# A change to a kernel

A Trainium2 kernel in raw Bass. Each change is traced through the code before it is run; then its result is given, and at the end why.

## The inputs

From the reference program:

~~~python
D_MODEL = 2048
BATCH = 1
SEQ = 256
DEPTH = 1
PLE_DIM = 256
MIX_WIDTH = D_MODEL
LRU_WIDTH = MIX_WIDTH // 2
LRU_BLOCKS = 16
LRU_BLOCK_DIM = LRU_WIDTH // LRU_BLOCKS
CONV_WIDTH = 4
LRU_C = 8.0
HEAD_DIM = 64
N_HEADS = (MIX_WIDTH - LRU_WIDTH) // HEAD_DIM
N_KV = 4
HEADS_PER_KV = N_HEADS // N_KV
KV_W = N_KV * HEAD_DIM
CMP_LEN = 32
CMP_STRIDE = 16
CMP_HIDDEN = 256
SEL_BLOCK = 64
N_SELECT = 16
N_LOCAL_FORCED = 2
WINDOW = 512
Q_BLOCK = 128
SEL_Q_CHUNK = 32
N_BUCKETS = 32
MAX_DISTANCE = 128
D_FF = 4 * D_MODEL
NORM_EPS = 1e-6
NEG_INF = -1e30
FORCE_SCORE = 1e4
IN_SIZES = (LRU_WIDTH, LRU_WIDTH, N_HEADS * HEAD_DIM, KV_W, KV_W, KV_W, KV_W, KV_W, KV_W, 3 * N_HEADS)
IN_DIM = sum(IN_SIZES)
SPLIT_POINTS = tuple(int(v) for v in np.cumsum(IN_SIZES)[:-1])
DEPTH_2 = 2
CTX_LEN = 256
GRID_W = 64
D_MIX = D_MODEL
ATT_WIDTH = D_MIX // 2
POOL_WIDTH = D_MIX // 4
CONV_WIDTH_2 = D_MIX - ATT_WIDTH - POOL_WIDTH
ATT_HEADS = 8
ATT_HD = ATT_WIDTH // (2 * ATT_HEADS)
def setup_inputs(seed=0):
    out = dict(first_inputs(seed))
    for name, value in second_inputs(seed + 1).items():
        if name != "x":
            out[name + "_2"] = value
    return out
def setup_inputs(seed=0):
    import zlib
    import numpy as np
    out = dict(_drawn_inputs(seed))
    spreads = {}
    factors = {'lru_ba': 8.0,
     'lru_bx': 8.0,
     'cmp_pe_k': 5.624,
     'b_mod_2': 5.995,
     'norm_g_2': 6.825,
     'lambda_q1_2': 8.0,
     'lambda_k1_2': 7.837,
     'lambda_q2_2': 64.0,
     'lambda_k2_2': 64.0,
     'subln_g_2': 22.844,
     'pool_scale_2': 8.0,
     'b_dw_2': 55.855,
     'conv_ln_g_2': 39.476,
     'conv_ln_b_2': 64.0}
    for name, (base, spread) in spreads.items():
        noise = np.random.default_rng([zlib.crc32(name.encode()), seed]).standard_normal(out[name].shape)
        drawn = base * np.exp(spread * noise) if base else spread * noise
        out[name] = jnp.asarray(drawn.astype(out[name].dtype))
    for name, factor in factors.items():
        out[name] = (out[name] * factor).astype(out[name].dtype)
    return out
~~~

## The kernel

This version passes the check below. Parts that the changes do not touch are left out, as marked.

~~~python
from contextlib import ExitStack
import numpy as np
import concourse.bass as bass
from concourse import mybir
F32 = mybir.dt.float32
F32R = mybir.dt.float32r
ALU = mybir.AluOpType
ACT = mybir.ActivationFunctionType
AX = mybir.AxisListType
P = 128
SEQ = 256
TB = SEQ // P
D = 2048
KT = D // P
CH = 512
UK = 4
UPC = KT // UK
# ... lines 18 to 74 left out
def build(nc, I, out):
    ctx = ExitStack()
    with ctx:
# ... lines 78 to 112 left out
        with region(0) as st:
            h = sb("h", [P, TB, D], F32, st)
            raw = sb("raw", [P, UPC, UK, CH], F32, st)
            ax_hi = sb("ax_hi", [P, KT, SEQ], F32R, st)
            ax_lo = sb("ax_lo", [P, KT, SEQ], F32R, st)
# ... lines 118 to 128 left out
        AX_END = HB + 4 * UPC * UK * CH + 2 * 4 * KT * SEQ
# ... lines 130 to 139 left out
        with region(AY) as st:
# ... lines 141 to 148 left out
            with ExitStack() as st2_:
# ... lines 150 to 153 left out
                thT = sb("thT", [P, 8, SEQ], F32, st2_)
# ... lines 155 to 163 left out
            zsc = sb("zsc", [P, 2, TB, CH], F32, st)
# ... lines 165 to 173 left out
        hi_half = HB + 4 * UPC * UK * CH + 4 * 8 * SEQ
# ... lines 175 to 239 left out
        W0, W1 = Work(0, HB + 4 * UPC * UK * CH, ax_hi, ax_lo), Work(1, AY, ay_hi, ay_lo)
# ... lines 241 to 323 left out
        PREPS = [
            dict(name="mix1", src=h, kt=KT, rms=True, late=True, mat=eye, xn=h, junk=yb[:, 2], hi=ax_hi, lo=ax_lo, off=0, tmp=None,
                 scale=lambda k: colmix[:, k:k + 1], shift=None, units=0),
            dict(name="m2_01", src=h, kt=KT, rms=True, mat=eye, xn=h, junk=thT[:, :, :].rearrange("p j t -> p (j t)"),
                 hi=ay_hi, lo=ay_lo, off=0, tmp=qT[:, :, :].rearrange("p (a k) t -> p a k t", k=2),
                 scale=lambda k: modc[:, 0, 1, 1, k:k + 1], shift=lambda k: modc[:, 0, 1, 0, k:k + 1], units=0),
            dict(name="nsa", src=o1, kt=8, rms=True, mat=flip,
                 xn=qT[:, :, :].rearrange("p (b a) t -> p b (a t)", b=TB), hi=ax_hi, lo=ax_lo, off=8,
                 tmp=None,
                 scale=lambda k: cols[:, C_GNSA + k:C_GNSA + k + 1], shift=None, units=0),
            dict(name="mlp", src=h, kt=KT, rms=False, mat=eye, xn=h, hi=ax_hi, lo=ax_lo, off=0, tmp=None,
# ... lines 335 to 341 left out
        for sm in (1, 0):
            PREPS.append(dict(
                name=f"m2_1{sm}", src=(h, xa)[sm], kt=KT, rms=True, mat=eye, xn=xa,
                junk=(zst[:, 0].rearrange("p a b -> p (a b)"), W1.e[:, :, :, :].rearrange("p a b c -> p (a b c)"))[sm],
                hi=(ax_hi, ay_hi)[sm], lo=(ax_lo, ay_lo)[sm], off=0, tmp=tmp,
                scale=lambda k, sm=sm: modc[:, 1, sm, 1, k:k + 1], shift=lambda k, sm=sm: modc[:, 1, sm, 0, k:k + 1], units=0))
        t, nr, nt = 0, 0, 0
        for pr in PREPS:
            pr["t0"], pr["r0"], pr["n0"] = t, nr, nt
# ... lines 351 to 353 left out
        PR = {pr["name"]: pr for pr in PREPS}
        def group(name, g):
            return PR[name], g, PR[name]["t0"] + g
        def steps(name):
            return range(PR[name]["kt"] // 2)
        class Unit:
            def __init__(self, ph, i, u, r, s, p, a):
# ... lines 361 to 363 left out
                self.slot, self.landed = r % UPC, 16 * (r // UPC + (2 if r % UPC == 1 else 1))
        def laid(order):
            out_, done, s_, p_, a_ = [], {}, 0, 0, -2
            for r_, name in enumerate(order):
# ... lines 368 to 370 left out
                if ph.split and k % UPC == 0:
                    a_ += 2
                out_.append(Unit(ph, k // UPC, k % UPC, r_, s_ if ph.split else None, None if ph.split else p_, a_))
# ... lines 374 to 395 left out
        PR["m2_00"]["units"], PR["m2_11"]["units"], PR["m2_10"]["units"] = GATE[-1].s + 1, X0[-1].s + 1, O0[-1].s + 1
# ... lines 397 to 400 left out
        def chunk(xs, i):
            return xs[UPC * i:UPC * i + UPC]
# ... lines 403 to 427 left out
        raw_in = [sem(f"raw_in{i}") for i in range(UPC)]
# ... lines 429 to 431 left out
        half_done, half_out = sem("half_done"), sem("half_out")
# ... lines 433 to 437 left out
        t_psum, t_tmp, a_hi, a_lo = sem("t_psum"), sem("t_tmp"), sem("a_hi"), sem("a_lo")
# ... lines 439 to 471 left out
        def ev(name):
            if name not in one_shot:
                one_shot[name] = sem(name)
            return one_shot[name]
        for n in ("x_in0", "x_in1", "x_in2", "vec_T", "vec_cols", "cvec_ready", "bias_out", "lam_dot", "lam_exp",
# ... lines 477 to 479 left out
                  "lru_q", "lru_sqrt", "lru_y", "lru_ysq", "lru_ss", "lru_rms", "lru_yn", "lru_hi",
# ... lines 481 to 508 left out
        vec(C_PEK, rows(I["cmp_pe_k"][0].rearrange("k n -> (k n)")))
        vec(C_PEV, rows(I["cmp_pe_v"][0].rearrange("k n -> (k n)")))
        for l in range(2):
            vec(C_DW + P * l, rows(I["w_dw_2"][l].rearrange("k n -> (k n)")))
        small.append((relb[0:32, :], I["rel_bias"]))
        assert len(small) == N_VEC, len(small)
        x_rows = I["x"][0].rearrange("(b p) n -> p b n", p=P)
        @block.sync
        def _(sp):
            sp.dma_start(eye[:, :], I["k_eye"]).then_inc(ev("x_in0"), 16)
            sp.dma_start(h[:, :, 0:CH], x_rows[:, :, 0:CH]).then_inc(ev("x_in0"), 16)
            for n, x in enumerate(HAND):
                if n == 1:
                    sp.wait_ge(ev("x_in0"), 48)
                    sp.dma_start(h[:, :, CH:2 * CH], x_rows[:, :, CH:2 * CH]).then_inc(ev("x_in1"), 16)
                    sp.wait_ge(raw_in[1], 16)
                    sp.wait_ge(raw_in[0], 16)
                if n == 2:
                    sp.dma_start(h[:, :, 2 * CH:D], x_rows[:, :, 2 * CH:D]).then_inc(ev("x_in2"), 16)
                if n == UPC:
                    sp.wait_ge(ones_set, 2)
                    for dst, src in small[8:]:
                        sp.dma_start(dst, src).then_inc(const_in, 16)
                if n >= UPC:
                    prev = HAND[n - UPC]
                    if prev.s is not None:
                        sp.wait_ge(lo_ready, 2 * prev.s + 2)
                    else:
                        sp.wait_ge(plain_used, prev.p + 1)
                if n == 0:
                    for kh in range(2):
                        ks = slice(2 * kh, 2 * kh + 2)
                        sp.dma_start(raw[:, 0, ks], x.ph.w[:, ks, wcols(x.ph, x.col)]).then_inc(raw_in[1 - kh], 16)
                elif x.ph.kind == "cmp":
                    src = I["cmp_w1_k" if x.u < 2 else "cmp_w1_v"][0].rearrange("(k p) n -> p k n", p=P)
                    sp.dma_start(raw[:, x.slot].rearrange("p a b -> p (a b)").rearrange("p (k n) -> p k n", n=256),
                                 src[:, 8 * (x.u % 2):8 * (x.u % 2) + 8, :]).then_inc(raw_in[x.slot], 16)
                elif x.ph.name == "in1g":
                    sp.dma_start(used(raw[:, x.slot], x).rearrange("p (k n) -> p k n", n=GATES), x.ph.w[:, :, wcols(x.ph, 0)])\
                      .then_inc(raw_in[x.slot], 16)
                elif x.ph.kind == "pp":
                    sp.dma_start(raw[:, x.slot, 0:2, :], I["ple_proj"][0].rearrange("(k p) n -> p k n", p=P)[
                        :, :, x.u * CH:x.u * CH + CH]).then_inc(raw_in[x.slot], 16)
                elif x.ph.kind == "modb":
                    l, col = MODB[x.i]
                    sp.dma_start(raw[:, x.slot], w_mod[l][:, UK * x.u:UK * x.u + UK, col * CH:col * CH + CH])\
                      .then_inc(raw_in[x.slot], 16)
                elif x.ph.name == "mlp":
                    q, j = x.i // 8, x.i % 8
                    if j < 4:
                        src = w_up[:, UK * x.u:UK * x.u + UK, q * D + j * CH:q * D + j * CH + CH]
                    else:
                        src = w_down[:, q * KT + UK * x.u:q * KT + UK * x.u + UK, (j - 4) * CH:(j - 3) * CH]
                    sp.dma_start(raw[:, x.slot], src).then_inc(raw_in[x.slot], 16)
                else:
                    sp.dma_start(raw[:, x.slot], x.ph.w[:, UK * x.k:UK * x.k + UK, wcols(x.ph, x.col)])\
                      .then_inc(raw_in[x.slot], 16)
            for n, (b, c_) in enumerate(((0, slice(0, CH)), (0, slice(CH, 3 * CH)), (0, slice(3 * CH, D)), (1, slice(3 * CH, D)))):
                sp.wait_ge(ev("fin_ready"), n + 1)
                sp.dma_start(out[0, b * P:b * P + P, c_], h[:, b, c_]).then_inc(ev("out_done"), 16)
            sp.wait_ge(ev("out_done"), 16 * 5)
        @block.tensor
        def _(pe):
            mm = nc.tensor.matmul
            def prep(name, groups=None):
                for g in groups or steps(name):
                    pr, g, n = group(name, g)
                    if pr["rms"] and g == 0 and "late" not in pr:
                        pe.wait_ge(xn_ready, 2 * pr["r0"] + 2)
                    if n >= 4:
                        pe.wait_ge(a_lo, n - 3)
                    for k in range(2):
                        for b in range(TB):
                            src = pr["xn"][:, b, (2 * g + k) * P:(2 * g + k) * P + P]
                            dst = ps[:, 4 + n % 4, (k * TB + b) * P:(k * TB + b + 1) * P]
                            if pr["mat"] is eye:
                                ins = nc.tensor.transpose(dst, src, eye[:, :])
                            else:
                                ins = mm(dst, src, flip[:, :], start=True, stop=True)
# ... lines 588 to 594 stand in the diff
                    if b == 0:
                        pe.wait_ge(lo_ready, 2 * x.s + kh + 1)
                    if x.u == 0 and a >= 3 and kh == 0:
                        pe.wait_ge(half_out, a - 2)
                    if i == 2 and middle is not None:
                        middle()
                    tt = slice(b * P, b * P + P)
                    dst = ps[:, bank, :]
                    for k in range(2 * kh, 2 * kh + 2):
                        kk, nth = UK * x.k + k, UK * x.u + k
                        mm(dst, hi_[:, kk, tt], whi[:, x.s % 2, k, :], start=(nth == 0), stop=False)
                        mm(dst, hi_[:, kk, tt], wlo[:, x.s % 2, k, :], start=False, stop=False)
                        ins = mm(dst, lo_[:, kk, tt], whi[:, x.s % 2, k, :], start=False, stop=(nth == KT - 1))
                    if x.u == UPC - 1 and (b, kh) == (0, 1):
                        ins.then_inc(half_done, 1)
                    if b == 1:
                        ins.then_inc(unit_used, 1)
            def gates_unit(x, A):
                pe.wait_ge(lo_ready, 2 * x.s + 2)
                pe.wait_ge(half_out, x.a - 1)
                hi_, lo_ = A
                w = GATES
                dst = ps[0:w, half(x, 0)[1], 0:SEQ]
                wh, wl = used(whi[:, x.s % 2], x), used(wlo[:, x.s % 2], x)
                for k in range(KT):
                    c_ = slice(k * w, k * w + w)
                    one = mm(dst, wh[:, c_], hi_[:, k, :], start=(k == 0), stop=False)
                    mm(dst, wh[:, c_], lo_[:, k, :], start=False, stop=False)
                    ins = mm(dst, wl[:, c_], hi_[:, k, :], start=False, stop=(k == KT - 1))
                one.then_inc(half_done, 1)
                ins.then_inc(unit_used, 2)
            def mod_products(y, bank):
                pe.wait_ge(raw_in[y.slot], y.landed)
                for k in range(UK):
                    ins = mm(ps[32 * k:32 * k + 32, bank, :], cvec[:, UK * y.u + k, :], raw[:, y.slot, k],
                             start=(y.u == 0), stop=(y.u == UPC - 1))
                ins.then_inc(plain_used, 1)
            def mod_columns(modp, bank):
                for j in range(4):
                    ins = mm(ps[:, bank, 2 * j:2 * j + 2], modp[:, j * P:j * P + P], sel[:, :], start=True, stop=True)
                ins.then_inc(ev("modc_sum"), 1)
            AX_, AY_ = (ax_hi, ax_lo), (ay_hi, ay_lo)
            pe.wait_ge(ev("x_in0"), 48)
            nc.tensor.transpose(ps[:, 3, 0:KT], vmix[:, :], eye[0:KT, 0:KT]).then_inc(ev("vec_T"), 1)
            prep("mix1", range(0, 2))
            def vectors():
                yield 0
                pe.wait_ge(ev("x_in2"), 16)
                prep("mix1", range(4, 8))
                yield 1
                pe.wait_ge(const_in, 16 * N_VEC)
                pe.wait_ge(ev("vec_cols"), 1)
                for v in range(VEC_TILES):
                    dst = ps[:, 3, v * P:v * P + P] if v < 4 else ps[:, 2, 0:P]
                    ins = nc.tensor.transpose(dst, vrows[:, v, :], eye[:, :])
                ins.then_inc(ev("vec_T"), 1)
                yield 3
                pe.wait_ge(ev("vec_cols"), 3)
                yield 5
                pe.wait_ge(ev("h_in"), 16 * N_CONST)
                mm(ps[0:16, 6, :], relb[:, :], onehot[:, :], start=True, stop=True).then_inc(ev("vec_T"), 1)
            def lru():
                for src, chunks, slot in ((zu, 2, 9), (zg, 4, 17)):
                    yield slot
                    pe.wait_ge(ev("vec_cols"), 4)
                    pe.wait_ge(half_out, 2 * chunks)
                    for j in range(8):
                        for b in range(TB):
                            ins = nc.tensor.transpose(ps[:, 4 + j // 2, ((j % 2) * TB + b) * P:((j % 2) * TB + b + 1) * P],
                                                      src[:, b, j * P:j * P + P], eye[:, :])
                    ins.then_inc(ev("lru_T"), 1)
                for hf in range(2):
                    yield 18 + 2 * hf
                    if hf == 0:
                        pe.wait_ge(ev("gT_ready"), 1)
                        pe.wait_ge(ev("lru_w"), 64)
                    else:
                        pe.wait_ge(ev("lru_sig"), 8)
                    pe.wait_ge(ev("xc_ready"), hf + 1)
                    for w, b0 in ((wabd, 4), (wxbd, 6)):
                        for j in range(4):
                            ins = mm(ps[:, b0 + j // 2, (j % 2) * SEQ:(j % 2) * SEQ + SEQ], w[:, 4 * hf + j, :],
                                     xc[:, 4 * hf + j, :], start=True, stop=True)
                        ins.then_inc(ev("lru_gates"), 1)
                yield 30
                pe.wait_ge(ones_set, 3)
                pe.wait_ge(ev("lru_sig"), 16)
                for j in range(8):
                    if j % 4 == 0:
                        pe.wait_ge(ev("lru_ysq"), j // 4 + 1)
                    ins = mm(ps[:, 4, 0:SEQ], ones[:, :], aT[:, j, :], start=(j == 0), stop=(j == 7))
                ins.then_inc(ev("lru_ss"), 1)
                yield 34
                pe.wait_ge(ev("lru_rms"), 1)
                prep("m2_01", range(0, 2))
                yield 35
                prep("m2_01", range(2, 4))
                yield 36
                prep("m2_01", range(4, 8))
            early, beside = Beside(vectors()), Beside(lru())
            for n, x in enumerate(IN1):
                if n < UPC:
                    pe.wait_ge(a_lo, PR["mix1"]["t0"] + 2 * (n + 1))
                done = [m_ for m_, at in enumerate(MOD0_AT) if n == at[3] + 1]
                def total():
                    pe.wait_ge(ev("modp_in"), done[0] + 1)
                    mod_columns(modp_a, 3)
                def second():
                    pe.wait_ge(ev("x_in1"), 16)
                    prep("mix1", range(2, 4))
                if x.ph.name == "in1g":
                    gates_unit(x, AX_)
                else:
                    hand_unit(x, AX_, total if done else second if n == 0 else None)
                early(n)
                for m_, at in enumerate(MOD0_AT):
                    for y in MOD0[4 * m_ + at.index(n):4 * m_ + at.index(n) + at.count(n)] if n in at else []:
                        if y.p == 0:
                            pe.wait_ge(ev("cvec_ready"), 1)
                        elif y.u == 0:
                            pe.wait_ge(ev("modc_set"), y.i)
                        mod_products(y, 3)
                beside(n)
            def nsa():
# ... lines 719 to 725 stand in the diff
                for j in range(8):
                    for b in range(TB):
                        ins = mm(ps[:, 3 + j // 2, ((j % 2) * TB + b) * P:((j % 2) * TB + b + 1) * P],
                                 zq[:, b, j * P:j * P + P], flip[:, :], start=True, stop=True)
                ins.then_inc(ev("nsa_qT"), 1)
                for half_ in range(2):
                    yield 1 + half_
                    if half_ == 0:
                        pe.wait_ge(ev("zgt_in"), 1)
                        for b in range(TB):
                            ins = mm(ps[:, 7, b * GATES:b * GATES + GATES], flip[:, :], zgt[:, b, :], start=True, stop=True)
                        ins.then_inc(ev("nsa_gr"), 1)
                        pe.wait_ge(ev("nsa_qc"), 1)
                        pe.wait_ge(ev("nsa_dup"), 8)
                        pe.wait_ge(ev("nsa_dup2"), 8)
                    else:
                        pe.wait_ge(ev("nsa_kc"), 1)
                    for j in range(8):
                        for b in range(TB):
                            ins = nc.tensor.transpose(
                                ps[:, 3 + j // 2, ((j % 2) * TB + b) * P:((j % 2) * TB + b + 1) * P],
                                kdup[b][:, 8 * half_ + j].rearrange("p a b -> p (a b)"), eye[:, :])
                    ins.then_inc(ev("nsa_kT"), 1)
                for x in CMP:
                    yield 4 + 2 * x.u
                    if x.u == 0:
                        pe.wait_ge(ev("blk_ready"), 4)
                        pe.wait_ge(ev("nsa_kc"), 2)
                    pe.wait_ge(raw_in[x.slot], x.landed)
                    w1 = raw[:, x.slot].rearrange("p a b -> p (a b)").rearrange("p (k n) -> p k n", n=256)
                    kv = x.u // 2
                    for hh in range(2):
                        for m_ in range(8):
                            ins = mm(ps[:, 3 + 2 * kv + hh, 0:60], w1[:, m_, hh * P:hh * P + P], blk[:, kv, 8 * (x.u % 2) + m_, :],
                                     start=(x.u % 2 == 0 and m_ == 0), stop=(x.u % 2 == 1 and m_ == 7))
                    ins.then_inc(plain_used, 1)
                yield 11
                pe.wait_ge(ev("nsa_gs"), 1)
                pe.wait_ge(ev("cmp_g"), 1)
                pe.wait_ge(ev("nsa_w2"), 48)
                for hh in range(2):
                    mm(ps[:, 7, 0:60], w2k[:, hh].rearrange("p a b -> p (a b)"), hg[:, 0, hh, :], start=(hh == 0), stop=(hh == 1))
                for g in range(4):
                    for hh in range(2):
                        ins = mm(ps[0:NCMP, 7, 64 + g * 64:128 + g * 64], hg[:, 1, hh, g * NCMP:g * NCMP + NCMP], w2v[:, hh, :],
                                 start=(hh == 0), stop=(hh == 1))
                ins.then_inc(ev("cmp_o"), 1)
                for n in range(len(BATCH) + 3):
                    yield 12 + n
                    if n == 0:
                        pe.wait_ge(ev("cmp_c"), 1)
                    if n < len(BATCH):
                        att, g, tb = BATCH[n]
                        if n >= 1:
                            pe.wait_ge(ev("S_sc"), n)
                        nk = NCMP if att == 0 else P * (tb + 1)
                        for r_ in range(4):
                            hd = 4 * g + r_
                            e = 64 * (hd % 2)
                            lq = qT[e:e + 64, hd // 2, tb * P:tb * P + P]
                            if att == 0:
                                rk = kcT[e:e + 64, g * NCMP:(g + 1) * NCMP]
                            else:
                                rk = kT[e:e + 64, (8 if att == 1 else 12) + g, 0:nk]
                            dst = ps[:, 3 + r_ % 2, (r_ // 2) * nk:(r_ // 2 + 1) * nk]
                            ins = mm(dst, lq, rk, start=True, stop=True)
                        ins.then_inc(ev("S_psum"), 1)
                    if n >= 3:
                        b_ = n - 3
                        att, g, tb = BATCH[b_]
                        nkb = 1 if att == 0 else tb + 1
                        pe.wait_ge(ev("S_PT"), b_ + 1)
                        if b_ >= 1:
                            pe.wait_ge(ev("S_o"), b_)
                        for r_ in range(4):
                            for kb in range(nkb):
                                if att == 0:
                                    lp, rv = PT[0:NCMP, r_, :], vcs[:, g, :]
# ... lines 804 to 827 left out
            for n, x in enumerate(CTX0[0:48]):
                if n < UPC:
                    pe.wait_ge(a_lo, PR["m2_01"]["t0"] + 2 * (n + 1))
                hand_unit(x, AY_)
                beside(n)
            for x in OUT1:
                if x.i == 0 and x.u >= 2:
                    pe.wait_ge(a_lo, PR["nsa"]["t0"] + 2 * (x.u - 1))
# ... lines 836 to 967 left out
            for n, x in enumerate(MLP):
# ... lines 969 to 971 left out
                if x.i == 0:
                    pe.wait_ge(a_lo, PR["mlp"]["t0"] + 2 * (x.u + 1))
# ... lines 974 to 1144 left out
            for n, x in enumerate(REST):
# ... lines 1146 to 1152 left out
                for name, n0 in (("ple", N_GATE), ("m2_00", N_X0), ("m2_11", N_CTX1), ("m2_10", N_X1)):
                    if n0 <= n < n0 + UPC:
                        pe.wait_ge(a_lo, PR[name]["t0"] + 2 * (n - n0 + 1))
                if x in O0[0:UPC] + O1[0:UPC]:
                    pe.wait_ge(ev("yT_lo"), 7 * (x in O1) + (7 if x.u == UPC - 1 else 5))
# ... lines 1158 to 1171 left out
        def _(act):
            A = nc.scalar.activation
            link = Chain(act, sem("act_order"))
            def norm(name, rows_=range(TB)):
                pr = PR[name]
# ... lines 1177 to 1184 left out
            def prep(name, groups=None):
                for g in groups or steps(name):
# ... lines 1187 to 1200 left out
                    act.wait_ge(t_tmp, n - pr["t0"] + pr["n0"] + 1)
# ... lines 1202 to 1237 left out
            halves = [slice(0, 4), slice(4, 8)]
            def lru():
# ... lines 1240 to 1256 left out
                for hf in range(2):
# ... lines 1258 to 1261 left out
                    for dst, f, cb in ((aT, ACT.Exp, 5), (thT, ACT.Tanh, 6)):
                        for j in range(4 * hf, 4 * hf + 4):
                            A(dst[:, j, :], rT[:, j, :], f, scale=spt[:, cb, j:j + 1]).then_inc(ev("lru_exp"), 1)
                for hf, hs in enumerate(halves):
                    yield 24 + hf
                    act.wait_ge(ev("lru_q"), hf + 1)
                    A(thT[:, hs, :], thT[:, hs, :], ACT.Sqrt).then_inc(ev("lru_sqrt"), 1)
                for hf, hs in enumerate(halves):
                    yield 27 + 2 * hf
                    act.wait_ge(ev("lru_y"), hf + 1)
                    A(aT[:, hs, :], xc[:, hs, :], ACT.Square).then_inc(ev("lru_ysq"), 1)
# ... lines 1273 to 1277 left out
                prep("m2_01", range(0, 2))
                yield 35
                prep("m2_01", range(2, 4))
                yield 36
                prep("m2_01", range(4, 8))
            def early():
# ... lines 1284 to 1296 left out
                norm("m2_01")
# ... lines 1298 to 1316 left out
            def nsa():
# ... lines 1318 to 1323 left out
                for hs in halves:
                    A(ax_hi[:, hs, :], thT[:, hs, :], ACT.Copy).then_inc(ev("lru_hi"), 1)
# ... lines 1326 to 1404 left out
            def context():
# ... lines 1406 to 1408 left out
                for n in range(5, 128):
# ... lines 1410 to 1479 left out
                    if n == 112:
                        act.wait_ge(ev("c_poolo"), 2)
                        A(ax_hi[:, 8:12, :], cgpr[:, :, :], ACT.Copy).then_inc(ev("e_hi"), 1)
                        act.wait_ge(ev("c_y"), 2)
                        A(ax_hi[:, 12:16, :], cgcT[:, :, :], ACT.Copy).then_inc(ev("e_hi"), 1)
                    if n in (113, 117):
                        act.wait_ge(ev("d_yT"), (n - 109) // 4)
                        for i in range(2):
                            hd = n - 113 + 2 * i
                            A(ax_hi[:, hd:hd + 2, :], pair(6 + i), ACT.Copy, scale=csub[:, 0:1]).then_inc(ev("e_hi"), 1)
# ... lines 1490 to 1670 left out
        def _(dve):
            V = nc.vector
            link = Chain(dve, sem("dve_order"))
            def norm(name, rows_=range(TB)):
                pr = PR[name]
# ... lines 1676 to 1681 left out
            def prep(name, groups=None):
                for g in groups or steps(name):
                    pr, g, n = group(name, g)
                    if pr["tmp"] is None:
# ... lines 1686 to 1688 left out
                        if pr["scale"] is None:
                            ins = V.tensor_tensor(pr["lo"][:, k:k + 2, :], src, f32v(pr["hi"][:, k:k + 2, :]), ALU.subtract)
                        else:
                            for k_ in range(2):
                                ins = V.scalar_tensor_tensor(out=pr["lo"][:, k + k_, :], in0=src[:, k_], scalar=pr["scale"](2 * g + k_),
                                                             in1=f32v(pr["hi"][:, k + k_, :]), op0=ALU.mult, op1=ALU.subtract)
                        ins.then_inc(a_lo, 1)
                        continue
                    dve.wait_ge(t_psum, n + 1)
                    if n >= 4:
                        dve.wait_ge(a_lo, n - 3)
# ... lines 1700 to 1706 left out
                    ins.then_inc(t_tmp, 1)
            def hand_low(x):
                for kh in range(2):
                    dve.wait_ge(hi_ready, 2 * x.s + kh + 1)
                    V.tensor_tensor(part(wlo[:, x.s % 2], x, kh), part(raw[:, x.slot], x, kh), f32v(part(whi[:, x.s % 2], x, kh)),
                                    ALU.subtract).then_inc(lo_ready, 1)
# ... lines 1713 to 1730 left out
            halves = [slice(0, 4), slice(4, 8)]
            def lru():
                yield 5
                dve.wait_ge(a_lo, PR["mix1"]["t0"] + 8)
# ... lines 1735 to 1761 left out
                link(V.tensor_scalar(spt[:, 3, :], spt[:, 3, :], 1.0, None, ALU.subtract))
# ... lines 1763 to 1772 left out
                for hf, hs in enumerate(halves):
                    yield 20 + hf
                    dve.wait_ge(ev("lru_sig"), 8 * hf + 8)
                    ins = V.tensor_tensor(igT[:, hs, :], igT[:, hs, :], xc[:, hs, :], ALU.mult)
                link(ins)
                for hf, hs in enumerate(halves):
                    yield 23 + hf
                    dve.wait_ge(ev("lru_exp"), 8 * hf + 8)
                    link(V.tensor_tensor(rT[:, hs, :], aT[:, hs, :], aT[:, hs, :], ALU.mult))
                    V.scalar_tensor_tensor(out=thT[:, hs, :], in0=rT[:, hs, :], scalar=1.0, in1=thT[:, hs, :],
# ... lines 1783 to 1785 left out
                for hf, hs in enumerate(halves):
                    yield 25 + 2 * hf
                    dve.wait_ge(ev("lru_sqrt"), hf + 1)
                    link(V.tensor_tensor(thT[:, hs, :], thT[:, hs, :], igT[:, hs, :], ALU.mult))
                    for j in range(4 * hf, 4 * hf + 4):
                        ins = V.tensor_tensor_scan(rT[:, j, :], aT[:, j, :], thT[:, j, :], 0.0, ALU.mult, ALU.add)
                    link(ins)
                    yield 26 + 2 * hf
                    V.tensor_tensor(xc[:, hs, :], rT[:, hs, :], gT[:, hs, :], ALU.mult).then_inc(ev("lru_y"), 1)
# ... lines 1795 to 1798 left out
                for j in range(8):
                    if j % 4 == 0:
                        yield 32 + j // 4
                    V.scalar_tensor_tensor(out=thT[:, j, :], in0=xc[:, j, :], scalar=cols[:, C_GLRU + j:C_GLRU + j + 1],
                                           in1=rsb[:, :], op0=ALU.mult, op1=ALU.mult).then_inc(ev("lru_yn"), 1)
                for first in (0, 2, 4):
                    yield 34 + first // 2
                    for g in range(first, first + 2 if first < 4 else 8):
                        dve.wait_ge(ev("modc_set"), 5 + g // 2)
                        prep("m2_01", [g])
            def keep(j):
                for b in range(TB):
                    a = 2 * j + b
                    dve.wait_ge(unit_used, 8 * j + 8) if b else dve.wait_ge(half_done, j + 1)
                    V.tensor_scalar(kept(j)[:, b], ps[:, a % 3, :], rinv[:, 5, b:b + 1], None, ALU.mult).then_inc(half_out, 1)
            def early():
                yield 1
                for b in range(TB):
                    dve.wait_ge(rms_ready, b + 1)
                    V.reciprocal(rinv[:, 5, b:b + 1], stat[:, 2 + b:3 + b]).then_inc(xn_ready, 1)
                dve.wait_ge(xn_ready, 2)
                dve.wait_ge(ev("vec_T"), 2)
                V.tensor_copy(cols[:, 0:512], ps[:, 3, :]).then_inc(ev("vec_cols"), 1)
                V.tensor_copy(cols[:, 512:640], ps[:, 2, 0:P]).then_inc(ev("vec_cols"), 1)
                yield 6
                dve.wait_ge(ev("vec_T"), 3)
                V.tensor_copy(crow[:, :], ps[0:16, 6, :]).then_inc(ev("vec_cols"), 1)
                dve.wait_ge(ev("h_in"), 16 * N_CONST)
                link(V.tensor_tensor(lamt[:, :, :, :], lamr[:, :, 0:4:2, :], lamr[:, :, 1:4:2, :], ALU.mult))
                V.tensor_reduce(lams[:, :, :], lamt[:, :, :, :], AX.X, ALU.add).then_inc(ev("lam_dot"), 1)
                yield 7
                norm("m2_01")
                yield 10
                dve.wait_ge(ev("lam_exp"), 1)
                link(V.tensor_tensor(lamc[:, :], lams[:, :, 0], lams[:, :, 1], ALU.subtract))
                for l in range(2):
                    V.tensor_scalar(lamc[:, l:l + 1], lamc[:, l:l + 1], LAM_INIT[l], None, ALU.add)
            def mod_set(l, m_, count):
                bm = cols[:, C_BMOD + 48 * l:C_BMOD + 48 * l + 2 * KT]
                dve.wait_ge(ev("modc_sum"), count)
                k0 = 4 * (m_ % 4)
                for sm in range(2):
                    col = ps[:, 3, sm:8:2]
                    if m_ < 4:
                        ins = V.tensor_tensor(modc[:, l, sm, 0, k0:k0 + 4], col, bm[:, k0:k0 + 4], ALU.add)
                    else:
                        link(V.scalar_tensor_tensor(out=modc[:, l, sm, 1, k0:k0 + 4], in0=col, scalar=1.0,
                                                    in1=bm[:, KT + k0:KT + k0 + 4], op0=ALU.add, op1=ALU.add))
                        ins = V.tensor_tensor(modc[:, l, sm, 1, k0:k0 + 4], modc[:, l, sm, 1, k0:k0 + 4],
                                              cols[:, C_NG2 + KT * l + k0:C_NG2 + KT * l + k0 + 4], ALU.mult)
                ins.then_inc(ev("modc_set"), 1)
            def mod_columns():
                for m_ in range(MODSS):
                    yield MOD0_AT[m_][3] + 1
                    mod_set(0, m_, m_ + 1)
            steps_ = [Beside(early()), Beside(mod_columns()), Beside(lru())]
            for n, x in enumerate((IN1 + CTX0[0:2])[2:]):
                if n >= 3 and n % 4 == 3:
                    keep(n // 4)
                if x is CTX0[1]:
                    dve.wait_ge(unit_used, 2 * IN1[-1].s + 2)
                    V.tensor_copy(zgT, ps[0:GATES, half(IN1[-1], 0)[1], 0:SEQ]).then_inc(half_out, TB)
                hand_low(x)
                for beside in steps_:
                    beside(n)
            def nsa():
                yield 0
                dve.wait_ge(ev("nsa_gr"), 1)
                for b in range(TB):
                    ins = V.tensor_scalar(zgt[:, b, :], ps[:, 7, b * GATES:b * GATES + GATES], rinv[:, 5, b:b + 1], None, ALU.mult)
                ins.then_inc(ev("zgt_in"), 1)
                for b in range(TB):
                    for i, src in enumerate((0, 1, 2, 4)):
                        V.tensor_copy(kdup[b][:, 4 * i:4 * i + 4, 1, :], zkv[:, b, src].rearrange("p (g d) -> p g d", d=64))\
                            .then_inc(ev("nsa_dup2"), 1)
                dve.wait_ge(ev("nsa_qT"), 1)
                dve.wait_ge(a_lo, PR["m2_01"]["t0"] + 8)
                V.tensor_copy(qT[:, :, :].rearrange("p (a b) t -> p a (b t)", b=2), ps[:, 3:7, :]).then_inc(ev("nsa_qc"), 1)
                for half_ in range(2):
                    yield 1 + half_
# ... lines 1879 to 1889 stand in the diff
                            for e in range(2):
                                rows = slice(64 * e, 64 * e + 64)
                                kt_ = kT[rows, 4 * kv:4 * kv + 4, e:SEQ]
                                src = bass.AP(kt_.tensor, kt_.offset, [list(kt_.ap[0]), [2, 16], [SEQ, 4], [16, NCMP]])
                                cb = (C_PEK, C_PEV)[kv]
                                pe_ = cols[rows, cb:cb + 16].unsqueeze(2).unsqueeze(3).broadcast_to([64, 16, 4, NCMP])
                                V.tensor_tensor(blk[rows, kv].rearrange("p m (g n) -> p m g n", g=4), src, pe_, ALU.add)\
                                    .then_inc(ev("blk_ready"), 1)
                yield 11
                dve.wait_ge(ev("cmp_o"), 1)
                link(V.tensor_copy(kcT[:, :], ps[:, 7, 0:60]))
                V.tensor_copy(vcs[:, :, :], ps[0:NCMP, 7, 64:320].rearrange("p (g n) -> p g n", g=4)).then_inc(ev("cmp_c"), 1)
                for n in range(len(BATCH) + 3):
                    yield 12 + n
                    if n < len(BATCH):
                        att, g, tb = BATCH[n]
                        dve.wait_ge(ev("S_psum"), n + 1)
                        if n % 6 == 0:
                            dve.wait_ge(ev("nsa_G"), 32 if n < 12 else 16 * (g + 1))
                        if n >= 3:
                            dve.wait_ge(ev("S_T"), n - 2)
                        nk = NCMP if att == 0 else P * (tb + 1)
                        u0, step = (159 - P * tb, 16) if att == 0 else (P - P * tb, 1)
                        for e in range(2):
                            bias = G[:, g % 2, e:4:2, u0:u0 + step * (nk - 1) + 1:step]
                            ins = V.scalar_tensor_tensor(
                                out=sc[n % 3][:, e:4:2, 0:nk],
                                in0=ps[:, 3 + e, 0:2 * nk].rearrange("p (r n) -> p r n", r=2),
                                scalar=0.125, in1=bias, op0=ALU.mult, op1=ALU.add)
                        ins.then_inc(ev("S_sc"), 1)
                        dve.wait_ge(ev("S_sc"), n + 1)
                        V.tensor_reduce(sst[:, n % 4, 0, :], sc[n % 3][:, :, 0:nk], AX.X, ALU.max, negate=True)\
                            .then_inc(ev("S_max"), 1)
                    if n >= 3:
                        b_ = n - 3
                        att, g, tb = BATCH[b_]
                        dve.wait_ge(ev("S_exp"), b_ + 1)
                        link(V.reciprocal(sst[:, b_ % 4, 2, :], sst[:, b_ % 4, 1, :]))
                        gt = gsig[:, tb, 12 * g + att:12 * g + 12:3]
                        if att == 0:
                            link(V.scalar_tensor_tensor(out=sst[:, b_ % 4, 3, :], in0=sst[:, b_ % 4, 2, :],
                                                        scalar=anyc[:, tb:tb + 1], in1=gt, op0=ALU.mult, op1=ALU.mult))
                        else:
                            link(V.tensor_tensor(sst[:, b_ % 4, 3, :], sst[:, b_ % 4, 2, :], gt, ALU.mult))
                        dve.wait_ge(ev("S_pv"), b_ + 1)
                        if b_:
                            dve.wait_ge(ev("S_o"), b_)
                        for r_ in range(4):
                            oc = o1[:, tb, (4 * g + r_) * 64:(4 * g + r_) * 64 + 64]
                            pv = ps[:, 7, r_ * 64:r_ * 64 + 64]
                            w = sst[:, b_ % 4, 3, r_:r_ + 1]
                            if att == 0:
                                ins = V.tensor_scalar(oc, pv, w, None, ALU.mult)
                            else:
                                ins = V.scalar_tensor_tensor(out=oc, in0=pv, scalar=w, in1=oc, op0=ALU.mult, op1=ALU.add)
                        ins.then_inc(ev("S_o"), 1)
                yield 12 + len(BATCH) + 4
                norm("nsa")
                yield 12 + len(BATCH) + 6
                prep("nsa")
            def evacuated(xs, i, b):
                x = chunk(xs, i)
                dve.wait_ge(unit_used, 2 * x[3].s + 2) if b else dve.wait_ge(half_done, x[0].a // 2 + 1)
                return ps[:, half(x[0], b)[1], :]
            def to_memory(xs, i):
                zi = i
                if zi >= 2:
                    dve.wait_ge(z_out[zi % 2], 16 * (zi // 2))
                for b in range(TB):
                    stage_ = zsc[:, zi % 2, b] if xs is CTX0 else zst[:, zi % 2, b]
                    V.tensor_copy(stage_, evacuated(xs, i, b)).then_inc(half_out, 1)
            beside = Beside(nsa())
            for n, x in enumerate((CTX0[0:48] + OUT1[0:2])[2:]):
                if n % 4 == 3:
                    to_memory(CTX0, n // 4)
                hand_low(x)
                beside(n)
            def gained(i):
# ... lines 1968 to 1998 left out
            def hT_part(c):
                dve.wait_ge(hT_hi, c + 1)
                V.tensor_tensor(ay_lo[:, UK * (c % 4):UK * (c % 4) + UK, :].rearrange("p (a b) c -> p a (b c)", b=2), ps[:, 4:6, :],
                                f32v(ay_hi[:, UK * (c % 4):UK * (c % 4) + UK, :]).rearrange("p (a b) c -> p a (b c)", b=2),
                                ALU.subtract).then_inc(hT_lo, 1)
# ... lines 2004 to 2026 left out
            def context():
                for n in range(128):
# ... lines 2029 to 2044 left out
                    if n - 2 in S_CTX:
# ... lines 2046 to 2051 left out
                        V.scalar_tensor_tensor(out=ce[:, 0, :], in0=ce[:, 1, :], scalar=cst[:, s_, 6:7],
                                               in1=ce[:, 0, :], op0=ALU.mult, op1=ALU.subtract).then_inc(ev("d_a"), 1)
# ... lines 2054 to 2059 left out
                    if n == 85:
# ... lines 2061 to 2064 left out
                        V.tensor_tensor(cbv[:, :, :], cbv[:, :, :], cln[:, 0, :].unsqueeze(1).broadcast_to([P, 4, SEQ]),
                                        ALU.subtract).then_inc(ev("e_mu"), 1)
# ... lines 2067 to 2088 left out
                    if n == 113:
                        for i, t_ in enumerate((cgpr, cgcT)):
                            dve.wait_ge(ev("e_hi"), i + 1)
                            V.tensor_tensor(ax_lo[:, 8 + 4 * i:12 + 4 * i, :], t_[:, :, :], f32v(ax_hi[:, 8 + 4 * i:12 + 4 * i, :]),
                                            ALU.subtract).then_inc(ev("e_lo"), 1)
                    if n in (114, 118):
                        for i in range(2):
                            hd = n - 114 + 2 * i
                            dve.wait_ge(ev("e_hi"), 3 + hd // 2)
                            V.scalar_tensor_tensor(out=ax_lo[:, hd:hd + 2, :], in0=ps[:, 6 + i, :].rearrange("p (g t) -> p g t", g=2),
                                                   scalar=csub[:, 0:1], in1=f32v(ax_hi[:, hd:hd + 2, :]),
                                                   op0=ALU.mult, op1=ALU.subtract).then_inc(ev("e_lo"), 1)
# ... lines 2101 to 2150 left out
            def mixing(l, W, xs):
# ... lines 2152 to 2161 left out
                def heads_low(i):
                    for m_ in range(2):
                        dve.wait_ge(ev("y_hi"), at["y_hi"] + 4 + 2 * i + m_)
                        hd = 4 * i + 2 * m_
                        V.scalar_tensor_tensor(out=W.lo[:, hd:hd + 2, :],
                                               in0=ps[:, (5, 3)[i] + m_, :].rearrange("p (g t) -> p g t", g=2),
                                               scalar=subcol[:, 0:1], in1=f32v(W.hi[:, hd:hd + 2, :]),
                                               op0=ALU.mult, op1=ALU.subtract).then_inc(ev("yT_lo"), 1)
                for n in range(54):
                    yield n
                    if n - 1 in S_AT:
# ... lines 2173 to 2178 left out
                        V.scalar_tensor_tensor(out=W.e[:, j % 2, 0, :], in0=W.e[:, j % 2, 1, :], scalar=stx[:, s_, 6:7],
                                               in1=W.e[:, j % 2, 0, :], op0=ALU.mult, op1=ALU.subtract).then_inc(ev("d_a"), 1)
# ... lines 2181 to 2201 left out
                    if n == 42:
                        dve.wait_ge(ev("c_s1"), at["c_s1"] + 1)
                        link(V.tensor_scalar(W.ln[:, 0, :], ps[:, 7, 0:SEQ], 1.0 / 512, None, ALU.mult))
                        V.tensor_tensor(bvx[:, :, :], bvx[:, :, :], W.ln[:, 0, :].unsqueeze(1).broadcast_to([P, 4, SEQ]),
                                        ALU.subtract).then_inc(ev("c_mu"), 1)
# ... lines 2207 to 2214 left out
                    if n == 48:
# ... lines 2216 to 2220 left out
                        V.tensor_tensor(W.lo[:, 8:12, :], gpr[:, :, :], f32v(W.hi[:, 8:12, :]), ALU.subtract).then_inc(ev("yT_lo"), 1)
# ... lines 2222 to 2228 left out
                    if n in (49, 50):
                        i = n - 49
                        dve.wait_ge(ev("y_hi"), at["y_hi"] + 2 + i)
                        V.tensor_tensor(W.lo[:, 12 + 2 * i:14 + 2 * i, :], W.gcT[:, 2 * i:2 * i + 2, :],
                                        f32v(W.hi[:, 12 + 2 * i:14 + 2 * i, :]), ALU.subtract).then_inc(ev("yT_lo"), 1)
# ... lines 2234 to 2312 left out
        def _(pool):
# ... lines 2314 to 2316 left out
            def prep(name, groups=None):
                for g in groups or steps(name):
# ... lines 2319 to 2321 left out
                    nc.gpsimd.tensor_tensor(pr["lo"][:, k:k + 2, :], pr["tmp"][:, n % 4], f32v(pr["hi"][:, k:k + 2, :]),
                                            ALU.subtract).then_inc(a_lo, 1)
# ... lines 2324 to 2343 left out
            prep("m2_01")
# ... lines 2345 to 2362 left out
            pool.wait_ge(a_lo, PR["mlp"]["t0"] + 8)
# ... lines 2364 to 2375 left out
            def window_sums():
# ... lines 2377 to 2388 left out
                TT(cd[:, :, :], cd[:, :, :], cup[:, :, 8:8 + SEQ], ALU.subtract).then_inc(ev("c_pool"), 1)
# ... lines 2390 to 2468 left out
            pool.wait_ge(a_lo, PR["m2_00"]["t0"] + 8)
            dma(kcr[:, :, :], z2v[:, :, 1024:2048]).then_inc(ev("kv_in"), 16)
            dma(vcr[:, :, :], z2v[:, :, 2048:3072]).then_inc(ev("kv_in"), 16)
            def mixing(l, W, xs):
# ... lines 2473 to 2496 left out
                TT(W.d[:, :, :], W.d[:, :, :], up[:, :, 8:8 + SEQ], ALU.subtract).then_inc(ev("c_pool"), 1)
# ... lines 2498 to 2569 left out
~~~

## The check

Each version is built for the chip and then run in the instruction-level simulator with its race detector on. The run must end, and the outputs must be finite and agree with the reference within bounds. A version can fail by a data race, a semaphore race, a deadlock, NaN or inf, wrong values, a read of memory that it has not written, or a refusal by the build. The simulator fills memory that was never written with NaN and refuses most reads of bytes that still belong to an earlier tile.

## Change 1, to the kernel above

~~~diff
--- before.py
+++ after.py
@@ -588,7 +588,7 @@
                     ins.then_inc(t_psum, 1)
             def hand_unit(x, A, middle=None):
                 hi_, lo_ = A
-                by_rows = x.u == UPC - 1
+                by_rows = x.u in (0, UPC - 1) and x.s > 0
                 for i in range(2 * TB):
                     b, kh = (i // 2, i % 2) if by_rows else (i % 2, i // 2)
                     a, bank = half(x, b)
@@ -719,7 +719,7 @@
                 yield 0
                 pe.wait_ge(half_out, 20)
                 pe.wait_ge(ev("modc_set"), MODSS)
-                pe.wait_ge(a_lo, PR["m2_01"]["t0"] + 8)
+                pe.wait_ge(t_tmp, PR["m2_01"]["n0"] + 8)
                 for b in range(TB):
                     ins = nc.tensor.transpose(ps[:, 7, b * GATES:b * GATES + GATES], zgT[:, b * P:b * P + P], eye[0:GATES, 0:GATES])
                 ins.then_inc(ev("nsa_gr"), 1)
@@ -1879,11 +1879,15 @@
                     dve.wait_ge(ev("nsa_kT"), half_ + 1)
                     if half_ == 0:
                         dve.wait_ge(t_psum, PR["m2_01"]["t0"] + 8)
+                    if half_ == 1:
+                        dve.wait_ge(ev("lru_hi"), 2)
+                        link(V.tensor_tensor(ax_lo[:, halves[1], :], thT[:, halves[1], :], f32v(ax_hi[:, halves[1], :]), ALU.subtract))
+                        yield 3
                     V.tensor_copy(kT[:, 8 * half_:8 * half_ + 8, :].rearrange("p (a b) t -> p a (b t)", b=2),
                                   ps[:, 3:7, :]).then_inc(ev("nsa_kc"), 1)
-                    hs = halves[half_]
-                    dve.wait_ge(ev("lru_hi"), half_ + 1)
-                    link(V.tensor_tensor(ax_lo[:, hs, :], thT[:, hs, :], f32v(ax_hi[:, hs, :]), ALU.subtract))
+                    if half_ == 0:
+                        dve.wait_ge(ev("lru_hi"), 1)
+                        link(V.tensor_tensor(ax_lo[:, halves[0], :], thT[:, halves[0], :], f32v(ax_hi[:, halves[0], :]), ALU.subtract))
                     if half_ == 0:
                         dve.wait_ge(ev("nsa_kc"), 1)
                         for kv in range(2):
~~~

### Trace

1. The hunks, in order.
 - Hunk 1: PE `hand_unit` takes row order for `x.u` 0 as well as 3, when `x.s > 0`. It touches banks from `half(x, b)` and `lo_ready`, `half_out`, `half_done`, `unit_used`, plus the place of `middle()`.
 - Hunk 2: PE `nsa` step 0 waits on `t_tmp` at `n0 + 8` instead of `a_lo` at `t0 + 8`. It guards writes to banks 3 to 7.
 - Hunk 3: in the DVE `nsa`, the half 1 `ax_lo` subtraction precedes the half 1 `kT` copy, and that copy (`nsa_kc` 2) moves from step 2 to step 3.

2. Hunk 1, trip order. For u=0, s>0 the trips are (b,kh) = (0,0), (0,1), (1,0), (1,1); before they were (0,0), (1,0), (0,1), (1,1).
 - Is every operand still awaited? `if b == 0: pe.wait_ge(lo_ready, 2 * x.s + kh + 1)` runs at trips 0 and 1, so both weight halves are ready before row 1 reads them.
 - `half_out` is awaited at `kh == 0`, which is still the first matmul of each row. `start=(nth == 0)` also falls there, at k=0.
 - Unit s=0 keeps the old order, so `second()` on `x_in1` does not move. A u=3 unit always has s of at least 3, so `x.s > 0` takes nothing from it.

3. Hunk 1, counts. `half_done` needs u=3, so it is unchanged. `unit_used` rises at (1,0) and (1,1), still two per unit. At the first rise both rows have read half 0 of the weights; the Trainium skill's TensorE page says matmuls start and complete in program order. A writer that reuses half 0 on that count is therefore safe.

4. Could row order deadlock? Chunk j+1 of IN1 has unit 4j+4 with a = 2j+2 and 2j+3.
 - Row 0 wants `half_out` 2j, given by `keep(j-1)`. Row 1 wants 2j+1, given by `keep(j)` for b=0, which needs only `half_done` j+1 from unit 4j+3.
 - The DVE enters `keep(j)` at shifted index 4j+3, after `hand_low` of unit 4j+4 at index 4j+2. Both `lo_ready` counts therefore exist beforehand.
 - First case, j=0: 0 and 1. Middle case, j=4: 8 and 9. At the last one, CTX0[0] follows the gates unit (a=18) with a = 20 and 21, wanting 18 and 19. `keep(8)` gives 18, and the `zgT` copy gives 20 after `unit_used` of the gates unit, already issued on PE. No cycle appears.
 - `hand_low` emits both halves back to back, so waiting for the second half earlier depends on nothing in this unit.

5. `middle()` at i == 2 for `total`: it is passed only at n = `at[3] + 1`, in units with u=2, so it still follows (1,0). It writes bank 3, while hand units in IN1 use banks a%3, as `keep` reads them. `mod_set` on the DVE comes after `hand_low` of unit n+2, so `total` does not need it. Other callers of `middle` are left out.

6. Hunk 2, PSUM. Does `t_tmp` 8 prove that banks 4 to 7 have been read?
 - mix1 has `tmp=None`, and its DVE branch ends in `continue` before `t_tmp`, so m2_01 has n0 = 0 and the wait is 8.
 - The DVE waits `t_psum`, then ends each tmp group with `ins.then_inc(t_tmp, 1)`; eight increments mean all eight groups have been copied out of PSUM into `qT`. Pool computes from `pr["tmp"]`, not PSUM. ACT waits on `t_tmp` first, with its operand line left out.
 - Bank 3 is covered by the kept `modc_set` wait, and `zgT` and the kept rows by `half_out` 20.

7. Hunk 2, the staging memory. Is `qT` overwritten while Pool still reads it? The DVE keeps `dve.wait_ge(a_lo, PR["m2_01"]["t0"] + 8)` directly before `V.tensor_copy(qT...)`. All eight Pool subtractions precede that, and each needs ACT's hi. Closed.

8. What runs earlier because of hunk 2? After the first `nsa_gr` the DVE writes `zgt` and the `kdup` duplicates, formerly after `a_lo` t0+8.
 - For group 7 the DVE waits `a_lo` at n-3 = t0+4, so `t_tmp` 8 still implies Pool's groups 0 to 3 of m2_01.
 - Still in flight may be groups 4 to 7, touching `qT`, `ay_hi` and `ay_lo`. All three must be live beside `kdup`: `qT` holds the queries while `kdup` is transposed, and CTX0 reads `ay`. The allocation lines are left out, but this simultaneous life argues against overlap.
 - CTX0 units 1 to 3 still await `a_lo` t0+4, +6, +8 before reading `ay`.

9. Hunk 3, half 0. It copies `kT`, awaits `lru_hi` 1, writes `ax_lo` half 0, then fills `blk`; the order is unchanged. `halves` is defined in the DVE scope, and the subtraction has the same operand forms as before.

10. Hunk 3, half 1. At step 2 the DVE waits `nsa_kT` 2 and `lru_hi` 2. PE's half 1 needs only `nsa_kc` 1, given in half 0. ACT issues both `lru_hi` copies in one loop with no wait between them, so 2 follows 1.
 - The linked `ax_lo` write now precedes `nsa_kc` 2, so any reader ordered through that count sees more than before.

11. Are banks 3 to 6 overwritten during the delay? PE's next write there is CMP u=0 at step 4, behind `pe.wait_ge(ev("nsa_kc"), 2)`. CTX0[3] and CTX0[4] use other banks. The yields 0, 1, 2, 3, 11 rise. kT rows 8 to 15 are read in the batches from step 12; `blk` reads rows 0 to 7 only.

12. Could step 3 block? Before the copy the DVE runs `to_memory(CTX0, 0)`, needing unit 3, and `hand_low(CTX0[5])`, needing ACT's hi of unit 5. PE stops on `nsa_kc` 2 only after unit 4.
 - Unit 4 needs its `lo` from DVE step 2 and `half_out` 20 and 21; `to_memory` gives 21 before the copy.
 - The load of CTX0[5] waits on the unit four places earlier in HAND. It would be a cycle only if CMP[0] stood four or more places ahead of CTX0[5]. The merge order is left out; PE uses CMP[0] after CTX0[4], which suggests a neighbouring place.

13. No printed line leads to a fault. The riskiest change is releasing PE onto banks 3 to 7 at `t_tmp` 8; the DVE's `t_tmp` increment on its PSUM reads closes it, and the retained `a_lo` wait closes `qT`. The remaining risk lies in unseen layout and load order. The forecast is a pass.

Verdict before the run: it passes the check (chance of passing: 83 in 100).

### Result

The version passed the check.

## Why change 1 passed

A near version failed with a data race:

~~~text
RaceCondition: Single-core race (core 0)
READ(thT) without proper synchronization with prior op WRITE(zsc) which is DVE instruction #273, but this READ is only synchronized with DVE instructions through #265.
Prior Instruction I-19362 : DVE TensorCopy wait:S[half_done]>=11 out=[dt.float32@zsc_set:[[2048, 128], [1, 512]]] in=[dt.float32@ps_set+1024:[[4096, 128], [1, 512]]]  update:S[half_out]++1
Current Instruction I-19370 : DVE TensorTensor wait:S[lru_hi]>=2 out=[dt.float32r@ax_lo_set+1024:[[4096, 128], [1, 1024]]] in=[dt.float32@thT_set+1024:[[2048, 128], [1, 1024]], dt.float32@ax_hi_set+1024:[[4096, 128], [1, 1024]]] op=AluOpType.subtract  update:S[dve_order]++1
~~~

From that version to this one:

~~~diff
--- before.py
+++ after.py
@@ -1880,11 +1880,13 @@
                     if half_ == 0:
                         dve.wait_ge(t_psum, PR["m2_01"]["t0"] + 8)
+                    if half_ == 1:
+                        dve.wait_ge(ev("lru_hi"), 2)
+                        link(V.tensor_tensor(ax_lo[:, halves[1], :], thT[:, halves[1], :], f32v(ax_hi[:, halves[1], :]), ALU.subtract))
+                        yield 3
                     V.tensor_copy(kT[:, 8 * half_:8 * half_ + 8, :].rearrange("p (a b) t -> p a (b t)", b=2),
                                   ps[:, 3:7, :]).then_inc(ev("nsa_kc"), 1)
-                    if half_ == 1:
-                        yield 3
-                    hs = halves[half_]
-                    dve.wait_ge(ev("lru_hi"), half_ + 1)
-                    link(V.tensor_tensor(ax_lo[:, hs, :], thT[:, hs, :], f32v(ax_hi[:, hs, :]), ALU.subtract))
+                    if half_ == 0:
+                        dve.wait_ge(ev("lru_hi"), 1)
+                        link(V.tensor_tensor(ax_lo[:, halves[0], :], thT[:, halves[0], :], f32v(ax_hi[:, halves[0], :]), ALU.subtract))
                     if half_ == 0:
                         dve.wait_ge(ev("nsa_kc"), 1)
~~~

The break point is the life of `thT`. `thT` is allocated with `st2_`, inside `with ExitStack() as st2_:`, while `zsc` is allocated later with `st`. That allows their bytes to overlap, and the message shows that they do by pairing `READ(thT)` with `WRITE(zsc)`.

In the DVE loop, `if n % 4 == 3: to_memory(CTX0, n // 4)` comes before `beside(n)`. At n = 3, `to_memory(CTX0, 0)` therefore fills `zsc[:, 0]` before `yield 3` resumes. The near version read `thT[:, hs, :]` for half 1 after that yield. Its `TensorTensor` I-19370 thus followed the `TensorCopy` I-19362, whose wait is `half_done>=11` (a = 20). It was synchronized with DVE only through #265, while the write is #273. Adding order alone would still leave later data in `thT`.

This version issues the half 1 subtraction at step 2, before `yield 3`, so it reads the LRU result first. It is wrapped in `link`, which updates `dve_order`; the body of `Chain` is left out. In half 1 only the `kT` copy from banks 3 to 6, which the near version made before the yield, now comes after it, and PE's `pe.wait_ge(ev("nsa_kc"), 2)` protects those banks. The deciding rule comes from the code's allocation and the message: the old tile's last read must precede the new tile's first write.

On a chip. No chip run of this version is shown, and a pass in the simulator leaves that open.

The trace in hindsight. The forecast was right, but the deciding point was not reached. Steps 10 to 12 traced the moved read and the `to_memory(CTX0, 0)` at n = 3, yet never asked whether `zsc` overlies `thT`; step 13 named the `t_tmp` release as riskiest instead. Recounted: a_lo n-3 = t0+4 for group 7, `half_out` 20 and 21 for a = 22 and 23, and `half_done` 11 for a = 20 all hold. Step 5 rested on other callers of `middle`, step 8 on layout, step 11 on the banks from `half`, step 12 on the merge order; those lines are left out. The run settles those doubts for the simulator only.

To carry over. When a read moves across a `yield` in interleaved code, list what the main loop issues at that step, and check whether any tile it writes was allocated over the scoped tile being read.
